# A change to a kernel

A Trainium2 kernel in Tile. Each change is traced through the code before it is run; then its result is given, and at the end why.

## The inputs

From the reference program:

~~~python
D_MODEL = 2048
BATCH = 1
SEQ = 256
DEPTH = 1
H_A = 8
KV_A = 2
HPG_A = H_A // KV_A
HD_A = 128
L_CMP = 32
STRIDE_CMP = 16
L_SEL = 64
N_SEL = 8
WIN_A = 512
H_B = 8
KV_B = 2
HPG_B = H_B // KV_B
HD_B = 64
WIN_B = 128
H_C = 4
HD_C = 128
BLK_C = 256
TOPK_C = 3
Q_BLOCK = 128
GATHER_CHUNK = 64
N_GROUPS = 4
EXP_PER_GROUP = 8
N_EXPERTS = N_GROUPS * EXP_PER_GROUP
D_EXPERT = 256
TOPK_EXPERT = 2
LN_EPS = 1e-5
NEG_INF = -1e30
Q_A_W = H_A * HD_A
KV_A_W = 3 * 2 * KV_A * HD_A
GATE_A_W = 3 * H_A
Q_B_W = H_B * HD_B
KV_B_W = KV_B * HD_B
C_W = H_C * HD_C
MERGE_W = 3 * D_MODEL
IN_WIDTHS = (Q_A_W, KV_A_W, GATE_A_W, Q_B_W, KV_B_W, KV_B_W, C_W, C_W, C_W, MERGE_W)
D_IN = sum(IN_WIDTHS)
kernel_name = 'hybrid_nsa_swa_moba_hmoe'
~~~

The reference program's inputs, by name, type and shape:

~~~text
x: float32 [1, 256, 2048]
w_in: float32 [1, 2048, 11032]
nsa_cmp_pos: float32 [1, 2, 32, 128]
nsa_cmp_w: float32 [1, 2, 32, 128, 128]
sink_b: float32 [1, 8]
w_br_a: float32 [1, 1024, 2048]
w_br_b: float32 [1, 512, 2048]
w_br_c: float32 [1, 512, 2048]
w_out: float32 [1, 2048, 2048]
ln1_g: float32 [1, 2048]
ln1_b: float32 [1, 2048]
w_group: float32 [1, 2048, 4]
b_group: float32 [1, 4]
w_router: float32 [1, 2048, 32]
b_router: float32 [1, 32]
w_gate: float32 [1, 32, 2048, 256]
w_up: float32 [1, 32, 2048, 256]
w_down: float32 [1, 32, 256, 2048]
ln2_g: float32 [1, 2048]
ln2_b: float32 [1, 2048]
~~~

## The kernel

This version passes the check below. Parts that the changes do not touch are left out, as marked.

~~~python
import math
from contextlib import ExitStack
import concourse.bass as bass
import concourse.tile as tile
from concourse import mybir
from concourse.masks import make_identity
from concourse._compat import with_exitstack
F32 = mybir.dt.float32
F32R = mybir.dt.float32r
I32 = mybir.dt.int32
AF = mybir.ActivationFunctionType
ALU = mybir.AluOpType
AX = mybir.AxisListType
PSUM = bass.MemoryType.PSUM
P = 128
T = 256
NB = 2
D = 2048
KD = D // P
# ... lines 20 to 24 left out
ALPHA = 2.0 ** 0.25
NE = 32
DE = 256
CAP = 64
MAX_EXT = 7
NRING0 = 1
NRING = 10
V_SLC, V_WIN, V_B, V_C, V_G = 0, 256, 512, 640, 1152
@with_exitstack
def hybrid_layer(ctx, tc, ins, out, taps=None):
    nc = tc.nc
    ve, sc, pe, gp = nc.vector, nc.scalar, nc.tensor, nc.gpsimd
    def tap(name, ap):
        if taps and name in taps:
            nc.sync.dma_start(out=taps[name], in_=ap)
# ... lines 40 to 42 left out
    def const(shape, nm, dt=F32):
        return cst.tile([P, *shape], dt, name=nm)
    def iota(nm, shape, pattern, base, mult):
        t = const(shape, nm)
        gp.iota(t, pattern=pattern, base=base, channel_multiplier=mult, allow_small_or_imprecise_dtypes=True)
        return t
    ring0 = ctx.enter_context(tc.tile_pool(name="ring0", bufs=1, side="left"))
    phase_a = ExitStack()
    w_pool = phase_a.enter_context(tc.tile_pool(name="wst", bufs=2, side="right", reuse_waits="tile"))
    o_pool = phase_a.enter_context(tc.tile_pool(name="oT", bufs=1, side="right", reuse_waits="tile"))
    psa_stack = ExitStack()
    psa = psa_stack.enter_context(tc.tile_pool(name="psa", bufs=1, space=PSUM, reuse_waits="tile"))
    psb_stack = ExitStack()
    psb = psb_stack.enter_context(tc.tile_pool(name="psb", bufs=1, space=PSUM, reuse_waits="tile"))
    xg_stack = ExitStack()
    xg = xg_stack.enter_context(tc.tile_pool(name="xg", bufs=1, side="left", reuse_waits="tile"))
    z_stack = ExitStack()
    zp = z_stack.enter_context(tc.tile_pool(name="zp", bufs=1, side="right", reuse_waits="tile"))
    def psum_mm(name):
        return psa.tile([P, 512], F32, tag="mm", bufs=4, name=name)
    def split(hi, lo, src):
        sc.copy(out=hi, in_=src)
        ve.tensor_tensor(out=lo, in0=src, in1=hi.bitcast(F32), op=ALU.subtract)
# ... lines 66 to 89 left out
    gp.iota(dist, pattern=[[-P, 2], [-1, P]], base=P, channel_multiplier=1, allow_small_or_imprecise_dtypes=True)
    mask = zp.tile([P, 2, P], F32, name="mask")
    gp.memset(mask, 0.0)
    gp.affine_select(out=mask[:, 0, :], in_=mask[:, 0, :], pattern=[[1, P]], compare_op=ALU.is_gt,
                     fill=-BIG, base=0, channel_multiplier=-1)
    gp.affine_select(out=mask[:, 1, :], in_=mask[:, 1, :], pattern=[[-1, P]], compare_op=ALU.is_ge,
                     fill=-BIG, base=0, channel_multiplier=1)
# ... lines 97 to 99 left out
    gp.iota(distc, pattern=[[P, 2], [-16, 15]], base=-31, channel_multiplier=1, allow_small_or_imprecise_dtypes=True)
    ve.tensor_scalar(out=okc, in0=distc, scalar1=0.0, scalar2=None, op0=ALU.is_ge)
    ve.tensor_scalar(out=maskc, in0=okc, scalar1=1.0, scalar2=BIG, op0=ALU.subtract, op1=ALU.mult)
# ... lines 103 to 106 left out
    for par in range(2):
        gp.affine_select(out=sel_k, in_=sel_k, pattern=[[-1, 30]], compare_op=ALU.not_equal, fill=1.0,
                         base=-32 * par, channel_multiplier=1)
# ... lines 110 to 115 left out
    def project(dst, scale=1.0):
# ... lines 117 to 119 left out
        ps = psum_mm(f"psz{i}")
# ... lines 121 to 124 left out
        sc.activation(out=dst, in_=ps[:, :T], func=AF.Copy, scale=scale)
    def zt(nm, nblk, tag=None, bufs=1):
# ... lines 127 to 129 left out
    gp.memset(cin_all[:, :, :, 30:32], 0.0)
    for kv in range(2):
# ... lines 132 to 135 left out
        for g in range(2):
            win = t[:, g, :].rearrange("p (n l) -> p l n", l=16)
            for h in range(2):
                ve.tensor_tensor(
                    out=src[:, 16 * h:16 * h + 16, 15 * g:15 * g + 15], in0=win[:, :, h:h + 15],
                    in1=pos_sb[:, kv, 16 * h:16 * h + 16].unsqueeze(2).to_broadcast([P, 16, 15]), op=ALU.add)
        cin.append(src)
    psc = psb.tile([P, 512], F32, tag="o", bufs=1, name="pscmp")
    def cmp_chunk(c):
        raw = load_chunk(ins["cmpw"][c], [2, 8, P], f"cw{c}")
        for l2 in range(4):
            for kv in range(2):
                for par in range(2):
                    q = 32 * (2 * kv + par)
                    l = 8 * c + 2 * l2 + par
                    pe.matmul(psc[q:q + 32, 0:P], cin[kv][:, l, :], raw[:, kv, 2 * l2 + par, :],
# ... lines 152 to 157 left out
    ve.tensor_copy(out=csum, in_=psc[:, 0:P])
# ... lines 159 to 164 left out
    ve.tensor_copy(out=kcmp.rearrange("p g n -> p (g n)"), in_=psk[:, 0:30])
    ve.tensor_copy(out=vcmp.rearrange("p g d -> p (g d)"), in_=psk[:, P:3 * P])
    vs = zp.tile([P, NB, NVT * NV], F32, tag="vs", name="vs")
    def project_tok(evac, src, ncol, name, ah=xh, al=xl, k0=0, nk=KD):
        pss = [psum_mm(f"ps{name}_{tb}") for tb in range(NB)]
        for c in range(nk // 4):
            wh, wl = split_chunk(src[c], 4, ncol, f"{name}_{c}")
            for tb in range(NB):
                t = slice(tb * P, tb * P + P)
                for k4 in range(4):
                    k = k0 + 4 * c + k4
                    for j, (a, b) in enumerate(((ah, wh), (ah, wl), (al, wh))):
                        pe.matmul(pss[tb][:, :ncol], a[:, k, t], b[:, k4, :], start=(k == k0 and j == 0),
                                  stop=(k == k0 + nk - 1 and j == 2))
        for tb in range(NB):
            evac(tb, pss[tb])
    for n in range(NVT):
        project_tok(lambda tb, p_: sc.copy(out=vs[:, tb, n * NV:(n + 1) * NV], in_=p_[:, :NV]), ins["wv"][n], NV, f"v{n}")
    ge = zp.tile([P, NB, 8, 3], F32, name="ge")
    glog = vs[:, :, V_G:V_G + 24].rearrange("p b (h c) -> p b h c", c=3)
    sc.activation(out=ge, in_=glog, func=AF.Exp, scale=-1.0)
    ve.tensor_scalar(out=ge, in0=ge, scalar1=1.0, scalar2=None, op0=ALU.add)
# ... lines 187 to 191 left out
    def attn_probs(name, q, k, bias, bias0, sink=None, gate=None):
        ps = psb.tile([P, 512], F32, tag="s", bufs=2, name=f"ps_{name}")
        pe.matmul(ps[:, 0:P], q[:, 0:P], k[:, 0:P], start=True, stop=True)
        pe.matmul(ps[:, P:3 * P], q[:, P:2 * P], k[:, 0:2 * P], start=True, stop=True)
# ... lines 196 to 198 left out
        ve.tensor_tensor_reduce(out=s[:, 0:P], in0=ps[:, 0:P], in1=bias0, scale=1.0, scalar=init,
                                op0=ALU.add, op1=ALU.max, accum_out=st[:, 0:1])
        ve.tensor_tensor_reduce(out=s[:, P:3 * P], in0=ps[:, P:3 * P], in1=bias, scale=1.0, scalar=init,
                                op0=ALU.add, op1=ALU.max, accum_out=st[:, 1:2])
        ve.tensor_scalar(out=st[:, 2:4], in0=st[:, 0:2], scalar1=-1.0, scalar2=None, op0=ALU.mult)
        sc.activation(out=s[:, 0:P], in_=s[:, 0:P], func=AF.Exp, bias=st[:, 2:3], accum_out=st[:, 4:5])
        last_exp[0] = sc.activation(out=s[:, P:3 * P], in_=s[:, P:3 * P], func=AF.Exp, bias=st[:, 3:4],
                                    accum_out=st[:, 5:6])
        if sink is not None:
            last_exp[0] = sc.activation(out=st[:, 6:8], in_=st[:, 2:4], func=AF.Exp, bias=sink)
            ve.tensor_tensor(out=st[:, 4:6], in0=st[:, 4:6], in1=st[:, 6:8], op=ALU.add)
        if gate is not None:
            ve.tensor_tensor(out=st[:, 4:6], in0=st[:, 4:6], in1=gate, op=ALU.mult)
        ve.reciprocal(out=st[:, 4:6], in_=st[:, 4:6])
        ve.tensor_scalar(out=s[:, 0:P], in0=s[:, 0:P], scalar1=st[:, 4:5], scalar2=None, op0=ALU.mult)
        ve.tensor_scalar(out=s[:, P:3 * P], in0=s[:, P:3 * P], scalar1=st[:, 5:6], scalar2=None, op0=ALU.mult)
# ... lines 215 to 218 left out
        sc.copy(out=pT, in_=pt[:, 0:3 * P])
# ... lines 220 to 223 left out
    def evac_o(po, p0, p1, chunk):
        sc.copy(out=oh_[p0:p1, chunk, :], in_=po[p0:p1, :T])
        ve.tensor_tensor(out=ol_[p0:p1, chunk, :], in0=po[p0:p1, :T],
                         in1=oh_[p0:p1, chunk, :].bitcast(F32), op=ALU.subtract)
    def cmp_probs(i, q):
        g = i // 4
        ps = psb.tile([P, 512], F32, tag="s", bufs=2, name=f"psc{i}")
        pv = ps[:, 0:30].rearrange("p (b n) -> p b n", b=2)
        for tb in range(NB):
# ... lines 233 to 235 left out
        ve.scalar_tensor_tensor(out=s, in0=distc, scalar=-(2.0 ** -(i + 1)), in1=pv, op0=ALU.mult, op1=ALU.add)
        ve.tensor_tensor(out=s, in0=s, in1=maskc, op=ALU.add)
        ve.tensor_reduce(out=mx, in_=s, axis=AX.X, op=ALU.max)
        ve.tensor_tensor(out=s, in0=s, in1=mx.unsqueeze(2).to_broadcast([P, 2, 15]), op=ALU.subtract)
        last_exp[0] = sc.activation(out=s, in_=s, func=AF.Exp)
        ve.tensor_reduce(out=mx, in_=s, axis=AX.X, op=ALU.add)
        ve.tensor_tensor(out=mx, in0=mx, in1=ge[:, :, i, 0], op=ALU.mult)
        ve.reciprocal(out=mx, in_=mx)
        ve.tensor_tensor(out=s, in0=s, in1=okc, op=ALU.mult)
        ve.tensor_tensor(out=s, in0=s, in1=mx.unsqueeze(2).to_broadcast([P, 2, 15]), op=ALU.mult)
        pt = psb.tile([P, 512], F32, tag="t", bufs=1, name=f"ptc{i}")
        for tb in range(NB):
            pe.transpose(pt[0:15, tb * P:(tb + 1) * P], s[:, tb, :], ident)
        cT = zp.tile([P, T], F32, tag="cT", bufs=2, name=f"cT{i}")
        sc.copy(out=cT[0:15, :], in_=pt[0:15, 0:T])
        return cT
    qb = []
    for i in range(8):
# ... lines 254 to 256 left out
        if i < 4:
            if i % 2 == 0:
                qb2 = zt(f"qb{i}", 2, "q2", 2)
            qb.append(qb2[:, i % 2])
# ... lines 261 to 267 left out
        bias = zp.tile([P, 2, P], F32, tag="bias", bufs=2, name=f"bias{i}")
        ve.scalar_tensor_tensor(out=bias[:, 1, :], in0=dist[:, 1, :], scalar=-slope, in1=mask[:, 1, :],
                                op0=ALU.mult, op1=ALU.add)
        ve.tensor_scalar(out=bias[:, 0, :], in0=dist[:, 0, :], scalar1=-slope, scalar2=None, op0=ALU.mult)
        biasw = zp.tile([P, 2, P], F32, tag="biasw", bufs=2, name=f"biasw{i}")
        ve.scalar_tensor_tensor(out=biasw, in0=dist, scalar=-slope, in1=mask, op0=ALU.mult, op1=ALU.add)
        bf = bias.rearrange("p a b -> p (a b)")
        bwf = biasw.rearrange("p a b -> p (a b)")
        b0 = bias[:, 1, :]
# ... lines 277 to 279 left out
        for br, (kt, vo) in enumerate(((kslc, V_SLC), (kwin, V_WIN))):
            pT = attn_probs(f"a{br}_{i}", qa[:, 0], kt[:, g], bf, b0, gate=ge[:, :, i, br + 1])
            c0 = vo + g * P
            attn_out(po, pT, vs[:, 0, c0:c0 + P], vs[:, 1, c0:c0 + P], False, br == 1)
# ... lines 284 to 287 left out
        c0 = V_B + 64 * g
        attn_out(po[h0:h0 + 64], pT, vs[:, 0, c0:c0 + 64], vs[:, 1, c0:c0 + 64], True, True)
        evac_o(po, h0, h0 + 64, 8 + r4)
        if i % 2 == 1:
# ... lines 292 to 294 left out
            c0 = V_C + c * P
            attn_out(po, pT, vs[:, 0, c0:c0 + P], vs[:, 1, c0:c0 + P], True, True)
            evac_o(po, 0, P, 12 + c)
    z_stack.close()
    psb_stack.close()
    wrg = const([KD, 36], "wrg")
    rbias = const([36], "rbias")
    g1T, b1T = const([KD], "g1T"), const([KD], "b1T")
    ones = const([P], "ones")
    gp.memset(ones, 1.0)
    nc.sync.dma_start(out=wrg, in_=ins["wr"])
    nc.sync.dma_start(out=rbias, in_=ins["br"].partition_broadcast(P))
    nc.sync.dma_start(out=g1T, in_=ins["ln1_gT"])
    nc.sync.dma_start(out=b1T, in_=ins["ln1_bT"])
    psc_stack = ExitStack()
    psc = psc_stack.enter_context(tc.tile_pool(name="psc", bufs=1, space=PSUM, reuse_waits="tile"))
    mp = phase_a.enter_context(tc.tile_pool(name="mp", bufs=1, side="right", reuse_waits="tile"))
    mh = mp.tile([P, KD, T], F32R, name="mTh")
    ml = mp.tile([P, KD, T], F32R, name="mTl")
    gm = {}
    def gate_tile(n, b):
        i = 3 * n + b
        t = xg.tile([P, NB, 512], F32, tag="gm", bufs=6, name=f"gm{i}")
        project_tok(lambda tb, p_: sc.copy(out=t[:, tb, :], in_=p_), ins["wg"][i], 512, f"g{i}")
# ... lines 319 to 322 left out
    rtmp = mp.tile([P, KD, 36], F32, name="rtmp")
    rsum = mp.tile([P, 2, 36], F32, name="rsum")
    ve.tensor_tensor(out=rtmp, in0=wrg, in1=b1T.unsqueeze(2).to_broadcast([P, KD, 36]), op=ALU.mult)
    ve.tensor_reduce(out=rsum[:, 0, :], in_=rtmp.rearrange("p k c -> p c k"), axis=AX.X, op=ALU.add)
    ve.tensor_tensor(out=wrg, in0=wrg, in1=g1T.unsqueeze(2).to_broadcast([P, KD, 36]), op=ALU.mult)
    ve.tensor_reduce(out=rsum[:, 1, :], in_=wrg.rearrange("p k c -> p c k"), axis=AX.X, op=ALU.add)
    prs = psc.tile([P, 2, 512], F32, tag="tr", bufs=1, name="prs")
    pe.matmul(prs[:, 0, 0:72], ones, rsum.rearrange("p a c -> p (a c)"), start=True, stop=True)
    ve.tensor_tensor(out=rbias, in0=rbias, in1=prs[:, 0, 0:36], op=ALU.add)
    ve.tensor_scalar(out=rsum[:, 1, :], in0=prs[:, 0, 36:72], scalar1=1.0 / D, scalar2=None, op0=ALU.mult)
    ve.tensor_tensor(out=wrg, in0=wrg, in1=rsum[:, 1:2, :].to_broadcast([P, KD, 36]), op=ALU.subtract)
    for n in range(4):
        for b, (k0, nk) in enumerate(((0, 8), (8, 4), (12, 4))):
            g = gm[n, b]
            sg = sc.activation(out=g, in_=g, func=AF.Sigmoid)
            tc.add_manual_dep(sg.ins, last_exp[0].ins.name,
                              mybir.DependencyInfo(mybir.DependencyClass.NoSync, mybir.DependencyReason.DATA),
                              reason="one table switch")
            def merge(tb, p_):
                ve.tensor_tensor(out=g[:, tb], in0=g[:, tb], in1=p_, op=ALU.mult)
                if b:
                    ve.tensor_tensor(out=gm[n, 0][:, tb], in0=gm[n, 0][:, tb], in1=g[:, tb], op=ALU.add)
            project_tok(merge, ins["wbr"][n][k0 // 4:], 512, f"b{n}{b}", oh_, ol_, k0, nk)
        pt = psc.tile([P, 4, T], F32, tag="tr", bufs=1, name=f"psm{n}")
        for tb in range(NB):
            for d in range(4):
                pe.transpose(pt[:, d, tb * P:(tb + 1) * P], gm[n, 0][:, tb, d * P:(d + 1) * P], ident)
        split(mh[:, 4 * n:4 * n + 4, :], ml[:, 4 * n:4 * n + 4, :], pt)
        if n < 2:
            for b in range(3):
                gate_tile(n + 2, b)
    xg_stack.close()
    e1 = ctx.enter_context(tc.tile_pool(name="e1", bufs=1, side="left", reuse_waits="tile"))
    r = e1.tile([P, NB, D], F32, name="res")
    st1 = const([NB, 4, 6], "st1")
    eps = const([1], "eps")
    warm = const([1], "warm")
    gp.memset(eps, EPS)
    pl = [psc.tile([P, 36], F32, tag=f"lg{tb}", bufs=1, name=f"pl{tb}") for tb in range(NB)]
    for n in range(4):
        xt = mp.tile([P, NB, 512], F32, tag="xt", bufs=2, name=f"xt{n}")
        nc.sync.dma_start(out=xt, in_=ins["x"][:, :, n * 512:(n + 1) * 512].rearrange("b p f -> p b f"))
        cs = slice(n * 512, n * 512 + 512)
        def residual(tb, p_):
            ve.scalar_tensor_tensor(out=r[:, tb, cs], in0=xt[:, tb], scalar=ALPHA, in1=p_, op0=ALU.mult, op1=ALU.add)
            ve.bn_stats(out=st1[:, tb, n, :], in_=r[:, tb, cs])
        project_tok(residual, ins["wo"][n], 512, f"o{n}", mh, ml)
        if n == 2:
            sc.activation(out=warm, in_=st1[:, 0, 2, 1:2], func=AF.Sqrt, scale=0.0, bias=eps)
        pt = psc.tile([P, 4, T], F32, tag="tr", bufs=1, name=f"psr{n}")
        rT = mp.tile([P, 4, T], F32, tag="rT", bufs=1, name=f"rT{n}")
        for tb in range(NB):
            t = slice(tb * P, tb * P + P)
# ... lines 376 to 384 stand in the diff
        rs = small([NB, 2], f"rs{nm}")
        for tb in range(NB):
            ve.bn_aggr(out=mv[:, tb, :], in_=st[:, tb, :, :])
        sc.activation(out=rs[:, :, 0], in_=mv[:, :, 1], func=AF.Sqrt, bias=eps)
        ve.reciprocal(out=rs[:, :, 0], in_=rs[:, :, 0])
        return mv, rs
    mv1, rs1 = norm_stats(st1, "1")
    ve.scalar_tensor_tensor(out=rs1[:, :, 1], in0=mv1[:, :, 0], scalar=-1.0, in1=rs1[:, :, 0], op0=ALU.mult, op1=ALU.mult)
    rev = iota("rev", [8], [[-1, 8]], 8, 0)
    lg = small([NB, 36], "lg")
    for tb in range(NB):
        ve.scalar_tensor_tensor(out=lg[:, tb, :], in0=pl[tb], scalar=rs1[:, tb, 0:1], in1=rbias, op0=ALU.mult, op1=ALU.add)
    gl_, el = lg[:, :, 0:4], lg[:, :, 4:36].rearrange("p b (g e) -> p b g e", g=4)
    def rev_bc(n, shape):
        t = rev[:, 8 - n:8]
        for _ in range(len(shape) - 2):
            t = t.unsqueeze(1)
        return t.to_broadcast(shape)
    class FirstMax:
        def __init__(self, src, nm):
            self.src, self.shape = src, list(src.shape)
            self.m = small(self.shape[1:-1] + [1], f"m_{nm}")
            self.k = small(self.shape[1:], f"k_{nm}")
            self.km = small(self.shape[1:-1] + [1], f"km_{nm}")
        def steps(self):
            n = self.shape[-1]
            return [
                lambda: ve.tensor_reduce(out=self.m, in_=self.src, axis=AX.X, op=ALU.max),
                lambda: ve.tensor_tensor(out=self.k, in0=self.src, in1=self.m.to_broadcast(self.shape), op=ALU.is_equal),
                lambda: ve.tensor_tensor(out=self.k, in0=self.k, in1=rev_bc(n, self.shape), op=ALU.mult),
                lambda: ve.tensor_reduce(out=self.km, in_=self.k, axis=AX.X, op=ALU.max),
                lambda: ve.tensor_tensor(out=self.k, in0=self.k, in1=self.km.to_broadcast(self.shape), op=ALU.is_equal),
            ]
    el2 = small([NB, 4, 8], "el2")
    f1, f2, fg = FirstMax(el, "e1"), FirstMax(el2, "e2"), FirstMax(gl_, "g")
    for a_, b_ in zip(f1.steps(), fg.steps()):
        a_()
        b_()
    ve.scalar_tensor_tensor(out=el2, in0=f1.k, scalar=-2.0 * BIG, in1=el, op0=ALU.mult, op1=ALU.add)
    for a_ in f2.steps():
        a_()
    gb = fg.k.unsqueeze(3).to_broadcast([P, NB, 4, 8])
    asg = small([NB, 4, 8], "asg")
    ve.tensor_tensor(out=asg, in0=f1.k, in1=f2.k, op=ALU.add)
# ... lines 429 to 520 stand in the diff
    def glu(pg, nslot, wsl, nm):
        hs = rp.tile([P, DE], F32, tag="hs", bufs=2, name=f"hs{nm}")
        sc.activation(out=hs[:nslot], in_=pg[:nslot, 0:DE], func=AF.Silu)
        ve.scalar_tensor_tensor(out=hs[:nslot], in0=hs[:nslot], scalar=wsl[:nslot, 0:1], in1=pg[:nslot, DE:2 * DE],
                                op0=ALU.mult, op1=ALU.mult)
        pt = psm.tile([P, 512], F32, tag="sm", bufs=1, name=f"pth{nm}")
        for f in range(2):
            pe.transpose(pt[:, f * nslot:(f + 1) * nslot], hs[:nslot, f * P:(f + 1) * P], ident[:nslot, :nslot])
        hT = rp.tile([P, 2, P], F32, tag="hT", bufs=2, name=f"hT{nm}")
        ve.tensor_copy(out=hT[:, :, :nslot], in_=pt[:, 0:2 * nslot].rearrange("p (f s) -> p f s", f=2))
        return hT
    def back_onehot(ps, nslot, split_at, nm):
        wsl = rp.tile([P, 2], F32, tag="wsl", bufs=2, name=f"wsl{nm}")
        GT = rp.tile([P, T], F32R, tag="GT", bufs=2, name=f"GT{nm}")
        for (p0, p1, col) in split_at:
            ve.tensor_copy(out=wsl[p0:p1, 0:1], in_=ps[p0:p1, col:col + 1])
        ve.tensor_copy(out=wsl[:nslot, 1:2], in_=ps[:nslot, NE:NE + 1])
        ve.tensor_scalar(out=GT[:nslot], in0=iott[:nslot], scalar1=wsl[:nslot, 1:2], scalar2=None, op0=ALU.is_equal)
        return wsl, GT
    def gather(G, nsl, dsts, nm):
        for k2 in range(KD // 2):
            ps = psm.tile([P, 2, T], F32, tag="xt", bufs=2, name=f"psx{nm}{k2}")
            for kk in range(2):
                k = 2 * k2 + kk
                for tb in range(NB):
                    for j, xx in enumerate((x1h, x1l)):
                        pe.matmul(ps[:, kk, :nsl], xx[:, tb, k * P:(k + 1) * P], G[:, tb, :nsl],
                                  start=(tb == 0 and j == 0), stop=(tb == 1 and j == 1))
            for q, dst in enumerate(dsts):
                for kk in range(2):
                    k = 2 * k2 + kk
                    src = ps[:, kk, q * P:(q + 1) * P]
                    if (q + kk) % 2 == 0:
                        sc.activation(out=dst[:, k, :], in_=src, func=AF.Identity, scale=g1T[:, k:k + 1], bias=b1T[:, k:k + 1])
# ... lines 555 to 608 stand in the diff
        ve.tensor_copy(out=cum[:, 0, :], in_=ext)
        cur = 0
        for sft in (1, 2, 4, 8, 16):
            ve.tensor_copy(out=cum[:, 1 - cur, 0:sft], in_=cum[:, cur, 0:sft])
            ve.tensor_tensor(out=cum[:, 1 - cur, sft:], in0=cum[:, cur, sft:], in1=cum[:, cur, 0:NE - sft], op=ALU.add)
            cur = 1 - cur
        incl = cum[:, cur, :]
        ve.tensor_tensor(out=prev, in0=incl, in1=ext, op=ALU.subtract)
# ... lines 617 to 623 stand in the diff
            v = rp.tile([P, 8], F32, tag="ov", bufs=1, name="ov")
            ei = rp.tile([P, 1], I32, tag="oei", bufs=1, name="oei")
            ve.tensor_scalar(out=ohe, in0=prev, scalar1=jt, scalar2=None, op0=ALU.is_le)
            ve.scalar_tensor_tensor(out=ohe, in0=incl, scalar=jt, in1=ohe, op0=ALU.is_gt, op1=ALU.mult)
            def pick(dst, src):
                ve.tensor_tensor(out=tmp, in0=ohe, in1=src, op=ALU.mult)
                ve.tensor_reduce(out=dst, in_=tmp, axis=AX.X, op=ALU.add)
            pick(v[:, 0:1], eidx)
            pick(v[:, 1:2], prev)
            ve.tensor_copy(out=ei, in_=v[:, 0:1])
            ve.tensor_tensor(out=v[:, 1:2], in0=jt, in1=v[:, 1:2], op=ALU.subtract)
            ve.tensor_scalar(out=v[:, 1:2], in0=v[:, 1:2], scalar1=1.0, scalar2=float(CAP), op0=ALU.add, op1=ALU.mult)
            cj = rp.tile([P, NB, NE + 1], F32, tag="ocj", bufs=1, name="ocj")
            ve.tensor_copy(out=cj[:, :, NE:NE + 1], in_=comb[:, :, NE:NE + 1])
            ve.memset(cj[:, :, 0:NE], 0.0)
            G = rp.tile([P, NB, 4 * CAP], F32R, tag="G", bufs=2, name="Gx")
            ve.tensor_scalar(out=G.rearrange("p b (a s) -> p b a s", a=4),
                             in0=iot.unsqueeze(1).unsqueeze(1).to_broadcast([P, NB, 4, CAP]), scalar1=0.0, scalar2=None,
                             op0=ALU.mult)
            for tb in range(NB):
                pick(v[:, 2:3], posm[:, tb, :])
                ve.tensor_tensor(out=v[:, 2:3], in0=v[:, 2:3], in1=v[:, 1:2], op=ALU.subtract)
                ve.tensor_scalar(out=G[:, tb, 0:CAP], in0=iot, scalar1=v[:, 2:3], scalar2=None, op0=ALU.is_equal)
                pick(cj[:, tb, 0:1], comb[:, tb, 0:NE])
            reg = nc.sync.value_load(ei[0:1, 0:1], min_val=0, max_val=NE - 1)
            xo = gather_x("xo")
            gather(G, 4 * CAP, [xo], "ox")
            ps = psm.tile([P, 512], F32, tag="sm", bufs=1, name="pslo")
            for tb in range(NB):
                pe.matmul(ps[:CAP, 0:NE + 1], G[:, tb, 0:CAP].bitcast(F32), cj[:, tb, :], start=(tb == 0), stop=(tb == NB - 1))
# ... lines 654 to 667 stand in the diff
                for n in range(2):
                    for f in range(2):
# ... lines 670 to 691 stand in the diff
    x = np.asarray(inputs["x"])[0]
    w_in = np.asarray(inputs["w_in"])[0]
    A = {}
    A["x"] = f(x.reshape(NB, P, D))
    A["xT"] = f(x.T.reshape(KD, P, T).transpose(1, 0, 2))
    qa, kva, ga = 0, 1024, 2560
    qb, kb, vb, qc, kc, vc, gmo = 2584, 3096, 3224, 3352, 3864, 4376, 4888
    kv = lambda br, w, g: kva + ((br * 2 + w) * 2 + g) * 128
    starts = [kv(0, 0, 0), kv(0, 0, 1), kv(0, 1, 0), kv(0, 1, 1), kv(1, 0, 0), kv(1, 0, 1), kv(2, 0, 0), kv(2, 0, 1)]
    blocks = [np.arange(s, s + 128) for s in starts + [kb]]
    for i in range(8):
        blocks.append(np.arange(qa + 128 * i, qa + 128 * i + 128))
        if i < 4:
            blocks.append(np.concatenate([np.arange(qb + 64 * h, qb + 64 * h + 64) for h in (i, 4 + i)]))
        if i % 2 == 1:
            blocks.append(np.arange(kc + 64 * (i - 1), kc + 64 * (i - 1) + 128))
            blocks.append(np.arange(qc + 64 * (i - 1), qc + 64 * (i - 1) + 128))
    cols = np.concatenate(blocks)
    A["wz"] = f(w_in[:, cols].reshape(KD, P, NZ, P).transpose(2, 1, 0, 3))
    vcols = np.concatenate([np.arange(kv(1, 1, 0), kv(1, 1, 0) + 256), np.arange(kv(2, 1, 0), kv(2, 1, 0) + 256),
                            np.arange(vb, vb + 128), np.arange(vc, vc + 512), np.arange(ga, ga + 24)])
    A["wv"] = f(w_in[:, vcols].reshape(4, 4, P, NVT, NV).transpose(3, 0, 2, 1, 4))
    A["wg"] = f(w_in[:, gmo:].reshape(4, 4, P, 3, 4, 512).transpose(4, 3, 0, 2, 1, 5).reshape(12, 4, P, 4, 512))
    A["cmpw"] = f(np.asarray(inputs["nsa_cmp_w"])[0].reshape(2, 4, 8, P, P).transpose(1, 3, 0, 2, 4))
    A["pos"] = f(np.asarray(inputs["nsa_cmp_pos"])[0].transpose(2, 0, 1))
    A["sink"] = f(np.asarray(inputs["sink_b"])[0])
    rows_b = np.concatenate([np.arange(64 * h, 64 * h + 64) for i in range(4) for h in (i, 4 + i)])
    wbr = np.concatenate([np.asarray(inputs["w_br_a"])[0], np.asarray(inputs["w_br_b"])[0][rows_b],
                          np.asarray(inputs["w_br_c"])[0]], 0)
# ... lines 721 to 723 left out
    for n in ("ln1_g", "ln1_b", "ln2_g", "ln2_b"):
        A[n] = f(np.asarray(inputs[n]).reshape(1, D))
    for n in ("ln1_g", "ln1_b"):
        A[n + "T"] = f(A[n].reshape(KD, P).T)
    wr = np.concatenate([np.asarray(inputs["w_group"])[0], np.asarray(inputs["w_router"])[0]], 1)
    A["wr"] = f(wr.reshape(KD, P, 36).transpose(1, 0, 2))
    A["br"] = f(np.concatenate([np.asarray(inputs["b_group"])[0], np.asarray(inputs["b_router"])[0]]))
    wg = np.asarray(inputs["w_gate"])[0].reshape(NE, KD, P, DE)
    wu = np.asarray(inputs["w_up"])[0].reshape(NE, KD, P, DE)
    A["wgu"] = f(np.concatenate([wg, wu], -1).transpose(0, 2, 1, 3))
    A["wd"] = f(np.asarray(inputs["w_down"])[0].reshape(NE, 2, P, 2, 1024).transpose(0, 2, 3, 1, 4))
    return A
def kernel(**inputs):
# ... lines 737 to 740 left out
    ins = {n: nc.dram_tensor(n, a.shape, mybir.dt.from_np(a.dtype), kind="ExternalInput").ap() for n, a in arrays.items()}
    out = nc.dram_tensor("out", (NB, P, D), F32, kind="ExternalOutput").ap()
    with tile.TileContext(nc) as tc:
        hybrid_layer(tc, ins, out)
    r = run_bass_kernel_spmd(nc, [arrays], core_ids=[0])
    return r.results[0]["out"].reshape(1, T, D)
~~~

## The check

Each version is built for the chip and then run in the instruction-level simulator with its race detector on. The run must end, and the outputs must be finite and agree with the reference within bounds. A version can fail by a data race, a semaphore race, a deadlock, NaN or inf, wrong values, a read of memory that it has not written, or a refusal by the build. The simulator fills memory that was never written with NaN and refuses most reads of bytes that still belong to an earlier tile. Tile gives a tile its slot at its first write; tiles of one tag take their slots in the order in which the code first writes them, while other ready work may be reordered; a deadlock over slots is found when the kernel is built. The race detector takes semaphore waits and drains, with what follows from them, as order. Queue order serves between TensorE's matmuls and transposes, except in the row-tile case below; on another engine it does not order a compute instruction's write after an earlier compute instruction's read, whatever the distance. It also counts as data races, when nothing orders them, two engines on one PSUM bank and 32-partition quadrant, reads included; two matmuls from different row tiles of one tiling mode into one bank and quadrant; and two Pool instructions in which different Q7 cores both read or both write the same 16 partitions, the cores being counted from each operand's start partition. A wait on an engine's compute instruction covers its earlier compute instructions. Most reads of SBUF or PSUM bytes last written under another tensor's name are refused, padding included.

## Change 1, to the kernel above

~~~diff
--- before.py
+++ after.py
@@ -376,9 +376,30 @@
             for d in range(4):
                 pe.transpose(pt[:, d, t], r[:, tb, n * 512 + d * P:n * 512 + (d + 1) * P], ident)
             (sc.copy if tb else ve.tensor_copy)(out=rT[:, :, t], in_=pt[:, :, t])
+        for tb in range(NB):
             for d in range(4):
                 k = 4 * n + d
-                pe.matmul(pl[tb], rT[:, d, t], wrg[:, k, :], start=(k == 0), stop=(k == KD - 1))
+                pe.matmul(pl[tb], rT[:, d, tb * P:tb * P + P], wrg[:, k, :], start=(k == 0), stop=(k == KD - 1))
+    phase_a.close()
+    psc_stack.close()
+    psa_stack.close()
+    rp = ctx.enter_context(tc.tile_pool(name="rp", bufs=1, side="right", reuse_waits="tile"))
+    rg = ctx.enter_context(tc.tile_pool(name="rg", bufs=1, side="right", reuse_waits="tile"))
+    psm = ctx.enter_context(tc.tile_pool(name="psm", bufs=1, space=PSUM, reuse_waits="tile"))
+    ring_no = [0]
+    def ring(nm):
+        j = ring_no[0]
+        ring_no[0] += 1
+        if j % (NRING0 + NRING) < NRING0:
+            return ring0.tile([P, 2048], F32, tag="ring", bufs=NRING0, name=nm)
+        return rg.tile([P, 2048], F32, tag="ring", bufs=NRING, name=nm)
+    def gather_x(nm):
+        return rp.tile([P, KD, P], F32, tag="xe", bufs=3, name=nm)
+    def norm_row(nm):
+        t = gather_x(nm).rearrange("p a b -> p (a b)")
+        nc.sync.dma_start(out=t[0:1, :], in_=ins[nm])
+        gp.partition_broadcast(t, t[0:1, :])
+        return t
     small = const
     def norm_stats(st, nm):
         mv = small([NB, 2], f"mv{nm}")
@@ -429,92 +450,31 @@
     ve.tensor_tensor(out=asg, in0=asg, in1=gb, op=ALU.mult)
     tri = small([P], "tri")
     gp.affine_select(out=tri, in_=ones, pattern=[[1, P]], compare_op=ALU.is_gt, fill=0.0, base=0, channel_multiplier=-1)
-    iot = iota("iot", [CAP], [[1, CAP]], 0, 0)
+    iot = iota("iot", [CAP], [[1, CAP]], 1, 0)
     iott = iota("iott", [T], [[1, T]], 1, 0)
     af = asg.rearrange("p b g e -> p b (g e)")
-    pp = psc.tile([P, 3, NE], F32, tag="lg0", bufs=1, name="pp")
+    pp = psm.tile([P, 3, NE], F32, tag="sm", bufs=1, name="pp")
     pe.matmul(pp[:, 0, :], tri, af[:, 0, :], start=True, stop=True)
     pe.matmul(pp[:, 1, :], ones, af[:, 0, :], start=True, stop=False)
     pe.matmul(pp[:, 1, :], tri, af[:, 1, :], start=False, stop=True)
     posm = small([NB, NE], "posm")
     ve.scalar_tensor_tensor(out=posm, in0=pp[:, 0:2, :], scalar=1.0, in1=af, op0=ALU.add, op1=ALU.mult)
-    ve.tensor_scalar(out=posm, in0=posm, scalar1=1.0, scalar2=None, op0=ALU.subtract)
-    x1h = e1.tile([P, NB, D], F32R, name="x1h")
-    x1l = e1.tile([P, NB, D], F32R, name="x1l")
-    for n in range(4):
-        c = slice(n * 512, n * 512 + 512)
-        for tb in range(NB):
-            sc.activation(out=x1h[:, tb, c], in_=r[:, tb, c], func=AF.Identity, scale=rs1[:, tb, 0:1], bias=rs1[:, tb, 1:2])
-            sc.activation(out=r[:, tb, c], in_=r[:, tb, c], func=AF.Identity, scale=rs1[:, tb, 0:1], bias=rs1[:, tb, 1:2])
-            (gp if tb else ve).tensor_tensor(out=x1l[:, tb, c], in0=r[:, tb, c], in1=x1h[:, tb, c].bitcast(F32), op=ALU.subtract)
-    gex = small([NB, 4], "gex")
-    gw = small([NB, 1], "gw")
-    ve.tensor_tensor(out=gex, in0=gl_, in1=fg.m.to_broadcast([P, NB, 4]), op=ALU.subtract)
-    sc.activation(out=gex, in_=gex, func=AF.Exp)
-    ve.tensor_reduce(out=gw, in_=gex, axis=AX.X, op=ALU.add)
-    w2 = small([NB, 4, 1], "w2")
-    w1 = small([NB, 4, 1], "w1")
-    ve.tensor_tensor(out=w2, in0=f2.m, in1=f1.m, op=ALU.subtract)
-    sc.activation(out=w2, in_=w2, func=AF.Exp)
-    ve.tensor_scalar(out=w1, in0=w2, scalar1=1.0, scalar2=None, op0=ALU.add)
-    ve.tensor_tensor(out=w1, in0=w1, in1=gw.unsqueeze(2).to_broadcast([P, NB, 4, 1]), op=ALU.mult)
-    ve.reciprocal(out=w1, in_=w1)
-    ve.tensor_tensor(out=w2, in0=w2, in1=w1, op=ALU.mult)
-    for f_, w_ in ((f1, w1), (f2, w2)):
-        ve.tensor_tensor(out=f_.k, in0=f_.k, in1=w_.to_broadcast([P, NB, 4, 8]), op=ALU.mult)
-    ve.tensor_tensor(out=f1.k, in0=f1.k, in1=f2.k, op=ALU.add)
-    comb = small([NB, NE + 1], "comb")
-    ve.tensor_tensor(out=comb[:, :, 0:NE].rearrange("p b (g e) -> p b g e", g=4), in0=f1.k, in1=gb, op=ALU.mult)
-    gp.iota(comb[:, :, NE:NE + 1], pattern=[[P, NB], [0, 1]], base=1, channel_multiplier=1,
-            allow_small_or_imprecise_dtypes=True)
-    pc = psc.tile([P, NE], F32, tag="lg1", bufs=1, name="pc")
-    pe.matmul(pc, ones, af[:, 0, :], start=True, stop=False)
-    pe.matmul(pc, ones, af[:, 1, :], start=False, stop=True)
-    cnt = small([NE], "cnt")
-    ext = small([NE], "ext")
-    n_ext = small([1], "n_ext")
-    n_ext_i = small([1], "n_ext_i", I32)
-    ve.tensor_copy(out=cnt, in_=pc)
-    ve.tensor_scalar(out=ext, in0=cnt, scalar1=float(CAP), scalar2=None, op0=ALU.is_gt)
-    for m in (2, 3):
-        ve.scalar_tensor_tensor(out=ext, in0=cnt, scalar=float(m * CAP), in1=ext, op0=ALU.is_gt, op1=ALU.add)
-    ve.tensor_reduce(out=n_ext, in_=ext, axis=AX.X, op=ALU.add)
-    ve.tensor_copy(out=n_ext_i, in_=n_ext)
-    tap("posm", posm)
-    tap("comb", comb)
-    phase_a.close()
-    psc_stack.close()
-    psa_stack.close()
-    rp = ctx.enter_context(tc.tile_pool(name="rp", bufs=1, side="right", reuse_waits="tile"))
-    ring_no = [0]
-    def ring(nm):
-        j = ring_no[0]
-        ring_no[0] += 1
-        if j % (NRING0 + NRING) < NRING0:
-            return ring0.tile([P, 2048], F32, tag="ring", bufs=NRING0, name=nm)
-        return rp.tile([P, 2048], F32, tag="ring", bufs=NRING, name=nm)
-    def gather_x(nm):
-        return rp.tile([P, KD, P], F32, tag="xe", bufs=3, name=nm)
-    def norm_row(nm):
-        t = gather_x(nm).rearrange("p a b -> p (a b)")
-        nc.sync.dma_start(out=t[0:1, :], in_=ins[nm])
-        gp.partition_broadcast(t, t[0:1, :])
-        return t
-    psm = ctx.enter_context(tc.tile_pool(name="psm", bufs=1, space=PSUM, reuse_waits="tile"))
     def slots_of(G, nslot, nm):
         ps = psm.tile([P, 512], F32, tag="sm", bufs=1, name=f"psl{nm}")
         for tb in range(NB):
             pe.matmul(ps[:nslot, 0:NE + 1], G[:, tb, :].bitcast(F32), comb[:, tb, :], start=(tb == 0), stop=(tb == NB - 1))
         return ps
-    def combine_back(y_h, y_l, GT, nslot, hf, nm):
-        for tb in range(NB):
-            ps = psm.tile([P, 2, 512], F32, tag="sc", bufs=1, name=f"psy{nm}{tb}{hf}")
-            for n in range(2):
+    def combine_back(y_h, y_l, GT, nslot, c0, ncol, nm, done=None):
+        for tb in range(NB):
+            ps = psm.tile([P, 2, 512], F32, tag="sc", bufs=1, name=f"psy{nm}{tb}{c0}")
+            for n in range(ncol // 512):
                 for j, y in enumerate((y_h, y_l)):
                     pe.matmul(ps[:, n, :], GT[:nslot, tb * P:(tb + 1) * P], y[:nslot, n * 512:(n + 1) * 512],
                               start=(j == 0), stop=(j == 1))
-            c = slice(hf * 1024, hf * 1024 + 1024)
-            ve.tensor_tensor(out=r[:, tb, c], in0=r[:, tb, c], in1=ps.rearrange("p a b -> p (a b)"), op=ALU.add)
+            c = slice(c0, c0 + ncol)
+            ve.tensor_tensor(out=r[:, tb, c], in0=r[:, tb, c], in1=ps.rearrange("p a b -> p (a b)")[:, 0:ncol], op=ALU.add)
+            if done:
+                done(tb)
     def y_half(nm):
         return (rp.tile([P, 1024], F32R, tag="yh", bufs=2, name=f"yh{nm}"),
                 rp.tile([P, 1024], F32R, tag="yl", bufs=2, name=f"yl{nm}"))
@@ -555,54 +515,118 @@
                     else:
                         ve.tensor_scalar(out=dst[:, k, :], in0=src, scalar1=g1T[:, k:k + 1], scalar2=b1T[:, k:k + 1],
                                          op0=ALU.mult, op1=ALU.add)
-    ln1_g, ln1_b = norm_row("ln1_g"), norm_row("ln1_b")
-    for n in range(4):
-        c = slice(n * 512, n * 512 + 512)
-        for tb in range(NB):
-            ve.scalar_tensor_tensor(out=r[:, tb, c], in0=r[:, tb, c], scalar=ALPHA, in1=ln1_g[:, c], op0=ALU.mult, op1=ALU.mult)
-            ve.scalar_tensor_tensor(out=r[:, tb, c], in0=ln1_b[:, c], scalar=ALPHA, in1=r[:, tb, c], op0=ALU.mult, op1=ALU.add)
-    for qd in range(NE // 4):
+    def onehots(qd):
         G = rp.tile([P, NB, 4 * CAP], F32R, tag="G", bufs=2, name=f"G{qd}")
         ve.tensor_tensor(
             out=G.rearrange("p b (e s) -> p b e s", e=4),
             in0=iot.unsqueeze(1).unsqueeze(1).to_broadcast([P, NB, 4, CAP]),
             in1=posm[:, :, 4 * qd:4 * qd + 4].unsqueeze(3).to_broadcast([P, NB, 4, CAP]), op=ALU.is_equal)
-        xe = [gather_x(f"xe{qd}{q}") for q in range(2)]
-        gather(G, 4 * CAP, xe, f"{qd}")
+        return G
+    def load_gu(e0):
+        ws = []
+        for c in range(4):
+            for e in range(2):
+                w = ring(f"wgu{e0 + e}_{c}")
+                nc.sync.dma_start(out=w, in_=ins["wgu"][e0 + e, :, 4 * c:4 * c + 4, :].rearrange("p k f -> p (k f)"))
+                ws.append(w)
+        return ws
+    def load_d(e, c0, ncol):
+        w = ring(f"wd{e}_{c0}").rearrange("p (f d) -> p f d", f=2)[:, :, 0:ncol]
+        nc.sync.dma_start(out=w, in_=ins["wd"][e, :, c0 // 1024, :, c0 % 1024:c0 % 1024 + ncol])
+        return w
+    def pair_up(e0, xe, wsl, ws, nm):
+        pg = psm.tile([P, 512], F32, tag="gu", bufs=1, name=f"pg{nm}")
+        for c in range(4):
+            for k4 in range(4):
+                k = 4 * c + k4
+                for e in range(2):
+                    pe.matmul(pg[e * CAP:(e + 1) * CAP, :], xe[:, k, e * CAP:(e + 1) * CAP],
+                              ws[2 * c + e][:, k4 * 512:(k4 + 1) * 512], start=(k == 0), stop=(k == KD - 1))
+        return glu(pg, P, wsl, nm)
+    def pair_down(wdn, hT, GT, c0, ncol, nm, done=None):
+        y_h, y_l = y_half(f"{nm}{c0}")
+        ps = psm.tile([P, 2, 512], F32, tag="dn", bufs=1, name=f"psd{nm}{c0}")
+        for n in range(ncol // 512):
+            for f in range(2):
+                for e in range(2):
+                    pe.matmul(ps[e * CAP:(e + 1) * CAP, n, :], hT[:, f, e * CAP:(e + 1) * CAP],
+                              wdn[e][:, f, n * 512:n * 512 + 512], start=(f == 0), stop=(f == 1))
+        split(y_h[:, 0:ncol], y_l[:, 0:ncol], ps.rearrange("p a b -> p (a b)")[:, 0:ncol])
+        combine_back(y_h, y_l, GT, P, c0, ncol, nm, done)
+    G0 = onehots(0)
+    x1h = e1.tile([P, NB, D], F32R, name="x1h")
+    x1l = e1.tile([P, NB, D], F32R, name="x1l")
+    for n in range(4):
+        c = slice(n * 512, n * 512 + 512)
+        for tb in range(NB):
+            sc.activation(out=x1h[:, tb, c], in_=r[:, tb, c], func=AF.Identity, scale=rs1[:, tb, 0:1], bias=rs1[:, tb, 1:2])
+            sc.activation(out=r[:, tb, c], in_=r[:, tb, c], func=AF.Identity, scale=rs1[:, tb, 0:1], bias=rs1[:, tb, 1:2])
+            (gp if tb else ve).tensor_tensor(out=x1l[:, tb, c], in0=r[:, tb, c], in1=x1h[:, tb, c].bitcast(F32), op=ALU.subtract)
+    xe0 = [gather_x(f"xe0{q}") for q in range(2)]
+    gather(G0, 4 * CAP, xe0, "0")
+    gex = small([NB, 4], "gex")
+    gw = small([NB, 1], "gw")
+    ve.tensor_tensor(out=gex, in0=gl_, in1=fg.m.to_broadcast([P, NB, 4]), op=ALU.subtract)
+    sc.activation(out=gex, in_=gex, func=AF.Exp)
+    ve.tensor_reduce(out=gw, in_=gex, axis=AX.X, op=ALU.add)
+    w2 = small([NB, 4, 1], "w2")
+    w1 = small([NB, 4, 1], "w1")
+    ve.tensor_tensor(out=w2, in0=f2.m, in1=f1.m, op=ALU.subtract)
+    sc.activation(out=w2, in_=w2, func=AF.Exp)
+    ve.tensor_scalar(out=w1, in0=w2, scalar1=1.0, scalar2=None, op0=ALU.add)
+    ve.tensor_tensor(out=w1, in0=w1, in1=gw.unsqueeze(2).to_broadcast([P, NB, 4, 1]), op=ALU.mult)
+    ve.reciprocal(out=w1, in_=w1)
+    ve.tensor_tensor(out=w2, in0=w2, in1=w1, op=ALU.mult)
+    for f_, w_ in ((f1, w1), (f2, w2)):
+        ve.tensor_tensor(out=f_.k, in0=f_.k, in1=w_.to_broadcast([P, NB, 4, 8]), op=ALU.mult)
+    ve.tensor_tensor(out=f1.k, in0=f1.k, in1=f2.k, op=ALU.add)
+    comb = small([NB, NE + 1], "comb")
+    ve.tensor_tensor(out=comb[:, :, 0:NE].rearrange("p b (g e) -> p b g e", g=4), in0=f1.k, in1=gb, op=ALU.mult)
+    gp.iota(comb[:, :, NE:NE + 1], pattern=[[P, NB], [0, 1]], base=1, channel_multiplier=1,
+            allow_small_or_imprecise_dtypes=True)
+    pc = psm.tile([P, NE], F32, tag="sm", bufs=1, name="pc")
+    pe.matmul(pc, ones, af[:, 0, :], start=True, stop=False)
+    pe.matmul(pc, ones, af[:, 1, :], start=False, stop=True)
+    cnt = small([NE], "cnt")
+    ext = small([NE], "ext")
+    n_ext = small([1], "n_ext")
+    n_ext_i = small([1], "n_ext_i", I32)
+    ve.tensor_copy(out=cnt, in_=pc)
+    ve.tensor_scalar(out=ext, in0=cnt, scalar1=float(CAP), scalar2=None, op0=ALU.is_gt)
+    for m in (2, 3):
+        ve.scalar_tensor_tensor(out=ext, in0=cnt, scalar=float(m * CAP), in1=ext, op0=ALU.is_gt, op1=ALU.add)
+    ve.tensor_reduce(out=n_ext, in_=ext, axis=AX.X, op=ALU.add)
+    ve.tensor_copy(out=n_ext_i, in_=n_ext)
+    total = nc.values_load(n_ext_i[0:1, 0:1], min_val=0, max_val=MAX_EXT)
+    def residual_init():
+        ln1_g, ln1_b = norm_row("ln1_g"), norm_row("ln1_b")
+        for n in range(4):
+            c = slice(n * 512, n * 512 + 512)
+            for tb in range(NB):
+                ve.scalar_tensor_tensor(out=r[:, tb, c], in0=r[:, tb, c], scalar=ALPHA, in1=ln1_g[:, c],
+                                        op0=ALU.mult, op1=ALU.mult)
+                ve.scalar_tensor_tensor(out=r[:, tb, c], in0=ln1_b[:, c], scalar=ALPHA, in1=r[:, tb, c],
+                                        op0=ALU.mult, op1=ALU.add)
+    for qd in range(NE // 4):
+        G = onehots(qd) if qd else G0
+        if qd:
+            xe = [gather_x(f"xe{qd}{q}") for q in range(2)]
+            gather(G, 4 * CAP, xe, f"{qd}")
+        else:
+            xe = xe0
         for q in range(2):
             e0 = 4 * qd + 2 * q
             nm = f"p{e0}"
             ps = slots_of(G[:, :, q * P:(q + 1) * P], P, nm)
             wsl, GT = back_onehot(ps, P, ((0, CAP, e0), (CAP, P, e0 + 1)), nm)
-            pg = psm.tile([P, 512], F32, tag="gu", bufs=1, name=f"pg{nm}")
-            for c in range(4):
-                wc = []
-                for e in range(2):
-                    w = ring(f"wgu{e0 + e}_{c}")
-                    nc.sync.dma_start(out=w, in_=ins["wgu"][e0 + e, :, 4 * c:4 * c + 4, :].rearrange("p k f -> p (k f)"))
-                    wc.append(w)
-                for k4 in range(4):
-                    k = 4 * c + k4
-                    for e in range(2):
-                        pe.matmul(pg[e * CAP:(e + 1) * CAP, :], xe[q][:, k, e * CAP:(e + 1) * CAP],
-                                  wc[e][:, k4 * 512:(k4 + 1) * 512], start=(k == 0), stop=(k == KD - 1))
-            hT = glu(pg, P, wsl, nm)
-            for hf in range(2):
-                wdn = []
-                for e in range(2):
-                    w = ring(f"wd{e0 + e}_{hf}")
-                    nc.sync.dma_start(out=w, in_=ins["wd"][e0 + e, :, hf].rearrange("p f d -> p (f d)"))
-                    wdn.append(w)
-                y_h, y_l = y_half(f"{nm}{hf}")
-                ps = psm.tile([P, 2, 512], F32, tag="dn", bufs=1, name=f"psd{nm}{hf}")
-                for n in range(2):
-                    for f in range(2):
-                        for e in range(2):
-                            pe.matmul(ps[e * CAP:(e + 1) * CAP, n, :], hT[:, f, e * CAP:(e + 1) * CAP],
-                                      wdn[e][:, f * 1024 + n * 512:f * 1024 + n * 512 + 512], start=(f == 0), stop=(f == 1))
-                split(y_h, y_l, ps.rearrange("p a b -> p (a b)"))
-                combine_back(y_h, y_l, GT, P, hf, nm)
-    total = nc.values_load(n_ext_i[0:1, 0:1], min_val=0, max_val=MAX_EXT)
+            ws = load_gu(e0)
+            if e0 == NE - 2:
+                break
+            hT = pair_up(e0, xe[q], wsl, ws, nm)
+            if e0 == 0:
+                residual_init()
+            for c0 in (0, 1024):
+                pair_down([load_d(e0 + e, c0, 1024) for e in range(2)], hT, GT, c0, 1024, nm)
     with tc.If(total > 0):
         cum = small([2, NE], "cum")
         prev = small([NE], "prev")
@@ -617,7 +641,7 @@
         jt = small([1], "jt")
         ve.memset(jt, 0.0)
         eidx = small([NE], "eidx")
-        ve.tensor_copy(out=eidx[:, 0:NE], in_=iot[:, 0:NE])
+        ve.tensor_scalar(out=eidx, in0=iot[:, 0:NE], scalar1=1.0, scalar2=None, op0=ALU.subtract)
         with tc.For_i(0, total, 1):
             ohe = rp.tile([P, NE], F32, tag="ohe", bufs=1, name="ohe")
             tmp = rp.tile([P, NE], F32, tag="otmp", bufs=1, name="otmp")
@@ -654,14 +678,14 @@
             wsl, GT = back_onehot(ps, CAP, ((0, CAP, 0),), "ox")
             pg = psm.tile([P, 512], F32, tag="gu", bufs=1, name="pgo")
             for c in range(4):
-                w = ring(f"wguo{c}")
+                w = gather_x(f"wguo{c}").rearrange("p a b -> p (a b)")
                 nc.sync.dma_start(out=w, in_=ins["wgu"][bass.ds(reg, 1), :, 4 * c:4 * c + 4, :].rearrange("e p k f -> p (e k f)"))
                 for k4 in range(4):
                     k = 4 * c + k4
                     pe.matmul(pg[:CAP, :], xo[:, k, 0:CAP], w[:, k4 * 512:(k4 + 1) * 512], start=(k == 0), stop=(k == KD - 1))
             hT = glu(pg, CAP, wsl, "ox")
             for hf in range(2):
-                w = ring(f"wdo{hf}")
+                w = gather_x(f"wdo{hf}").rearrange("p a b -> p (a b)")
                 nc.sync.dma_start(out=w, in_=ins["wd"][bass.ds(reg, 1), :, hf].rearrange("e p f d -> p (e f d)"))
                 y_h, y_l = y_half(f"ox{hf}")
                 ps = psm.tile([P, 2, 512], F32, tag="dn", bufs=1, name=f"psdo{hf}")
@@ -670,22 +694,32 @@
                         pe.matmul(ps[:CAP, n, :], hT[:, f, :CAP], w[:, f * 1024 + n * 512:f * 1024 + n * 512 + 512],
                                   start=(f == 0), stop=(f == 1))
                 split(y_h[:CAP], y_l[:CAP], ps[:CAP].rearrange("p a b -> p (a b)"))
-                combine_back(y_h, y_l, GT, CAP, hf, "ox")
+                combine_back(y_h, y_l, GT, CAP, 1024 * hf, 1024, "ox")
             ve.tensor_scalar(out=jt, in0=jt, scalar1=1.0, scalar2=None, op0=ALU.add)
     ln2_g, ln2_b = norm_row("ln2_g"), norm_row("ln2_b")
     st2 = small([NB, 4, 6], "st2")
-    for tb in range(NB):
-        for n in range(4):
+    hT = pair_up(NE - 2, xe[1], wsl, ws, nm)
+    sc.activation(out=warm, in_=hT[:, 0, 0:1], func=AF.Sqrt, scale=0.0, bias=eps)
+    for n in range(4):
+        def stats(tb, n=n):
             ve.bn_stats(out=st2[:, tb, n, :], in_=r[:, tb, n * 512:(n + 1) * 512])
+        pair_down([load_d(NE - 2 + e, n * 512, 512) for e in range(2)], hT, GT, n * 512, 512, nm, stats)
     mv2, rs2 = norm_stats(st2, "2")
-    for tb in range(NB):
-        for n in range(4):
-            c = slice(n * 512, n * 512 + 512)
-            ve.scalar_tensor_tensor(out=r[:, tb, c], in0=r[:, tb, c], scalar=mv2[:, tb, 0:1], in1=ln2_g[:, c],
-                                    op0=ALU.subtract, op1=ALU.mult)
-            ve.scalar_tensor_tensor(out=r[:, tb, c], in0=r[:, tb, c], scalar=rs2[:, tb, 0:1], in1=ln2_b[:, c],
-                                    op0=ALU.mult, op1=ALU.add)
-            nc.sync.dma_start(out=out[tb, :, c], in_=r[:, tb, c])
+    ve.scalar_tensor_tensor(out=rs2[:, :, 1], in0=mv2[:, :, 0], scalar=-1.0, in1=rs2[:, :, 0], op0=ALU.mult, op1=ALU.mult)
+    for n in range(4):
+        c = slice(n * 512, n * 512 + 512)
+        for tb in range(NB):
+            if n == 3 and tb:
+                continue
+            v = r[:, tb, c]
+            ve.scalar_tensor_tensor(out=v, in0=v, scalar=mv2[:, tb, 0:1], in1=ln2_g[:, c], op0=ALU.subtract, op1=ALU.mult)
+            ve.scalar_tensor_tensor(out=v, in0=v, scalar=rs2[:, tb, 0:1], in1=ln2_b[:, c], op0=ALU.mult, op1=ALU.add)
+            nc.sync.dma_start(out=out[tb, :, c], in_=v)
+    c, v = slice(1536, 2048), r[:, 1, 1536:2048]
+    sc.activation(out=v, in_=v, func=AF.Identity, scale=rs2[:, 1, 0:1], bias=rs2[:, 1, 1:2])
+    gp.tensor_tensor(out=v, in0=v, in1=ln2_g[:, c], op=ALU.mult)
+    gp.tensor_tensor(out=v, in0=v, in1=ln2_b[:, c], op=ALU.add)
+    nc.sync.dma_start(out=out[1, :, c], in_=v)
 def pack(inputs):
     import numpy as np
     f = lambda a: np.ascontiguousarray(a)
~~~

### Trace

1. Hunks in order.
 - Router: the `pl` matmuls move to their own `tb` loop. `phase_a`, `psc_stack` and `psa_stack` close before `norm_stats`. Pools `rp`, `rg` and `psm` open there.
 - One-hots: `iot` base 0 becomes 1, the `posm` subtraction goes, `pp` and `pc` move to `psm` tag "sm", and `combine_back` takes `c0, ncol, done`.
 - Experts: helpers `onehots`, `load_gu`, `load_d`, `pair_up`, `pair_down` appear. `G0` and `xe0` come early, `values_load` moves ahead of the loop, and the last pair breaks out before `pair_up`.
 - Overflow: `eidx` is `iot` minus 1, and the weights use tag "xe".
 - Tail: the last pair is computed after the `If`, in 512-column pieces, followed by the final norm with one chunk on ScalarE and Pool.

2. Router hunk. `rT[:, d, tb * P:tb * P + P]` has the same columns as the old `t`. `pl[0]` and `pl[1]` have separate tags, hence separate banks, so each `start=(k == 0)` clears only its own bits. The values are the same.

3. Do late reads of `pl` lose their bank? `lg` reads `pl[tb]` after `psc_stack.close()`. The first `psm` write is `pp`, whose matmul reads `af`, which comes from `asg`, then `f1.k`, then `lg`. The `psx0...` writes need `G0`, then `posm`, then `pp`. Every early `psm` write therefore follows the `pl` read by data. Whether the builder accepts a tile touched after its pool closes is not shown, so nothing is concluded from it.

4. PSUM total in `psm`: sm 1, xt 2, sc 2, gu 1, dn 2, which makes 8 banks of 8. `pp` is 96 fp32 and fits "sm". The groups in `pp` run one after another: `[:,0]` is finished before `[:,1]` starts, so the cleared bits do no harm; the Trainium skill's PSUM page says only bits are cleared, not data.

5. Index base. `posm = (pp + 1) * af` is 1-based for assigned tokens and 0 otherwise, and `iot` is 1..64. Position 0 gives 1 and matches column 0; position 63 gives 64 and matches column 63; 0 matches none. In the overflow, `posm - 64*m` against 1..64 selects positions 64..127 for m=1, and an unassigned token gives -64. `eidx` = 0..31. These values agree with the old ones.

6. Residual order. `x1l` reads `r` before `residual_init` scales it, and the first `combine_back` is written after `residual_init` at `e0 == 0`. `comb` is defined before the first `slots_of` call. The order of accesses to `r` holds.

7. Slots of "xe", 3 buffers. `xe00` and `xe01` are followed by `ln1_g` in the third slot; `ln1_b` waits for `xe00`, whose last reader `pair_up(0)` is written earlier. In the overflow, `xe71` stays live, `xo` holds a second slot, and `wguo0..3` and `wdo0..1` pass through the third, each free after its own matmuls. After the `If`, `ln2_g`, `ln2_b` and `xe71` need exactly 3. No cycle with slots taken from a free pool.

8. Ring. Fifteen full pairs use 15*12 = 180 tiles. `ws` of pair 30 is j=180..187: remainders 4..10 (7 in `rg`) and 0 (`ring0`). `load_d` is j=188..195, remainders 1..8, all `rg`. Three go into free slots and the rest follow as the `ws` tiles are released by `pair_up`, which comes first in the code. No wait closes on itself.

9. Which values does the tail take? At e0=30 the loop executes `wsl, GT = back_onehot(ps, P, ((0, CAP, e0), (CAP, P, e0 + 1)), nm)`, then `ws = load_gu(e0)`, then `break`. The tail is `hT = pair_up(NE - 2, xe[1], wsl, ws, nm)` and `pair_down(..., hT, GT, ...)`. Is any of `xe, wsl, ws, nm, GT` rebound in between? `xe`, `ws` and `nm` are not on any printed line of the `If`. But the overflow body has the context line `wsl, GT = back_onehot(ps, CAP, ((0, CAP, 0),), "ox")`. It sits under `with tc.If` and `with tc.For_i`, and Python `with` opens no scope. The body is traced once whether or not the branch is taken at run time. So at the tail `wsl` is tile `wslox` and `GT` is `GTox`.

10. What do those tiles hold? `back_onehot` with nslot=64 writes `wsl[0:64, 0:1]`, `wsl[:64, 1:2]` and `GT[:64]`. The tail calls `glu(pg, P, wsl, nm)` with nslot=128, so it reads `wsl[:128, 0:1]`: partitions 64..127 were never written under `wslox`. Tag "wsl" has 2 buffers, so the slot's bytes there were last written as `wslp28` or `wslp30`. If `total` is 0 the body is skipped and all 128 partitions are in that state. Could the taken branch repair it? No line writes `[64:128]` of the ox tiles, so both branches reach the bad read. `combine_back(..., GT, P, ...)` then reads `GT[:128]` likewise.

11. Could the bytes happen to be pair 30's own, in the same slot? Even then the name differs from the reader's, and such a read is refused. With the refusal absent, weights and token indices of another pair would give wrong sums.

12. Remaining tail. `warm` reads `hT` with scale 0 and the finite bias `eps`. The stats chunk n covers the same columns as `pair_down` chunk n. The final chunk is `(r*rs - mv*rs)*g + b`, equal to the other form. The Pool operands are all in SBUF. Nothing more turns up here.

13. Weighing. The rebinding of `wsl` and `GT` is certain on every schedule and for either value of `total`. The first consumer is the `scalar_tensor_tensor` in `glu` for the last pair, reading `wsl[:128, 0:1]`. The closed-pool access to `pl`, or a tile of the loop body used outside it, could draw a build refusal, but no printed line establishes one. The expected first failure is a read of bytes unwritten under that tile and still holding another's.

Verdict before the run: it reads memory that it has not written, or goes out of bounds (chance of passing: 4 in 100).

### Result

The version deadlocked.

~~~text
DeadlockException: Deadlock detected!
Tile xo_8865 (needed by I-8795, BassTileConditionalBlock from kernel.py::630) is waiting for a slot of tag 'xe' of pool 'rp' (bufs=3); only 1 of that tag's slots is held (by xe71_8541), but this control-flow block can't start until as many are free as its body uses.
Tile wd31_512_9116 (needed by I-9117, InstDMACopy from kernel.py::535) is waiting for a slot of tag 'ring' of pool 'rg' (bufs=10); all of that tag's slots are held by wd30_0_9091, wd30_512_9114, wd31_0_9093, wgu30_0_8779, wgu30_1_8783, wgu30_2_8787, wgu30_3_8791, wgu31_0_8781, wgu31_1_8785, wgu31_2_8789.
If the tiles on a line above must be live at the same time, raise bufs= for their tag or give some of them another tag.
  line 777, in kernel: with tile.TileContext(nc) as tc:
~~~

## Trying a fix

The message says that `xe71` holds one of three `xe` slots, while the conditional block starts only when its body's slots are free. The body writes seven tiles of that tag: `xo`, four `wguo` and two `wdo`. Two free slots did not suffice. `xe71` stays held because the change put its last reader, `pair_up(NE - 2, ...)`, after the `If`. Step 7 counted the body's slots one at a time. The second line follows: seven `wgu` tiles and three `wd` tiles fill `rg`, and the `wgu` tiles wait for that same `pair_up`. The repair here releases `xe71` before the block; running only `pair_up` there needs no more SBUF, whereas `bufs=4` might raise the body's use too. `hT` and `GT` must then survive the body's rebinding, as step 9 found for `wsl` and `GT`.

~~~diff
--- before.py
+++ after.py
@@ -621,7 +621,8 @@
             wsl, GT = back_onehot(ps, P, ((0, CAP, e0), (CAP, P, e0 + 1)), nm)
             ws = load_gu(e0)
+            hT = pair_up(e0, xe[q], wsl, ws, nm)
             if e0 == NE - 2:
+                last_hT, last_GT = hT, GT
                 break
-            hT = pair_up(e0, xe[q], wsl, ws, nm)
             if e0 == 0:
                 residual_init()
@@ -699,5 +700,5 @@
     ln2_g, ln2_b = norm_row("ln2_g"), norm_row("ln2_b")
     st2 = small([NB, 4, 6], "st2")
-    hT = pair_up(NE - 2, xe[1], wsl, ws, nm)
+    hT, GT = last_hT, last_GT
     sc.activation(out=warm, in_=hT[:, 0, 0:1], func=AF.Sqrt, scale=0.0, bias=eps)
     for n in range(4):
~~~

All three `xe` slots and the eight `wgu` tiles can be released before the block. The tail's eight `wd` tiles fit the ten `rg` slots. Across the `If` only one `hT` and one `GT` are held, of two slots each, and the body writes one of each. `wslp30` is read before it is rebound. Space is unchanged. What remains is a fault that the early deadlock hid, perhaps in the PSUM pool handover or the final norm. Chance of passing: 79 in 100.

The patched version passed the check.

The pass confirms that reading `xe71` ahead of the block removes the deadlock; the patched version was not run on a chip. The patch cures the fault for the check. It gives up computing the last pair's gate and up projections after the `If`; `pair_down` and the statistics stay there. Another tag for the overflow weights, in place of "xe", might also have removed the deadlock; `wsl` and `GT` would still have to be saved before the body. No run tested the saved `last_GT` alone.

## Why change 1 failed

The rule comes from the message: a control-flow block cannot start until as many slots of a tag are free as its body uses. Before the change, the last reader of `xe[1]` stood ahead of the `If`, and the body's weights came from `ring`, whose outside tiles had all been read by then.

On a chip. The build stops while the instructions are being ordered, so no program exists and nothing reaches a chip.

The trace in hindsight. Step 7 went wrong: "`wguo0..3` and `wdo0..1` pass through the third, each free after its own matmuls." It assumed that slots rotate inside the block while an outside tile stays live, but an `If` is scheduled as one unit.

Step 8 counted the ring correctly, but "No wait closes on itself" ignored that `pair_up` stands behind the block.

Steps 9 to 11 found a second fault, the rebinding of `wsl` and `GT` in the body. It is plain in the code, but the build stopped first, so its effect was not run. In the patched version `pair_up` reads `wsl` before the body rebinds it, and the tail takes `last_hT` and `last_GT`. Step 13 ranked that read first although a slot deadlock stops the build before any read.

To carry over. When a tile stays live across a control-flow block such as a `tc.If`, for example because its last reader was moved behind it, count for each tag the slots held outside by tiles that the body does not use plus those the body uses as a whole, and compare the sum with `bufs`. The body's use is counted in slots, not tiles, so it is at most `bufs`: the patched body still writes seven "xe" tiles and passes with three slots. Do not count on a rotation inside the body to lower its demand: here seven tiles over three slots left no room for one held outside.
